# Removing the separate semaphore for consumed projection weight pieces, together with new start times and rate for the early step groups

A Trainium2 kernel in raw Bass, reviewed for correctness before it was run.

## The reference

~~~python
import math
import jax, jax.numpy as jnp
from jax import lax
import numpy as np
D_MODEL = 1024
BATCH = 1
SEQ = 512
DEPTH = 2
HEAD_DIM = 64
N_MIXERS = 4
MIX_W = D_MODEL // N_MIXERS
HEADS_PER_MIXER = MIX_W // HEAD_DIM
N_MIX_HEADS = N_MIXERS * HEADS_PER_MIXER
N_IN_PIECES = 11
IN_COLS = N_IN_PIECES * MIX_W
BLOCK = 128
SGU_CHUNK = 128
DILATED_PATTERNS = ((128, 1), (512, 4), (2048, 16))
CONV_WIDTH = 3
PEER_HEADS = 8
PEER_N_KEYS = 128
PEER_N_EXPERTS = PEER_N_KEYS * PEER_N_KEYS
PEER_HALF = 128
PEER_QUERY_DIM = 2 * PEER_HALF
PEER_TOPK = 16
PEER_TOKEN_CHUNK = 128
RMS_EPS = 1e-6
NEG = -1e30
kernel_name = "hybrid_sgu_dilated_conv_stickbreak_peer"
def _rms(x, g):
    xf = x.astype(jnp.float32)
    y = xf * lax.rsqrt(jnp.mean(xf * xf, axis=-1, keepdims=True) + RMS_EPS)
    return (y * g.astype(jnp.float32)).astype(x.dtype)
def _alibi_slopes(n):
    return jnp.asarray(np.array([2.0 ** (-8.0 * (i + 1) / n) for i in range(n)], dtype=np.float32))
def _sgu_mixer(u, v, w_s, b_s, g_v):
    B, S, _ = u.shape
    H, hd, C = HEADS_PER_MIXER, HEAD_DIM, SGU_CHUNK
    u = jax.nn.gelu(u).reshape(B, S, H, hd)
    v = _rms(jax.nn.gelu(v).reshape(B, S, H, hd), g_v.reshape(H, hd))
    v = v.reshape(B, S // C, C, H, hd)
    tril = jnp.tril(jnp.ones((C, C), dtype=bool))
    w = jnp.where(tril[None], w_s, 0.0).astype(v.dtype)
    mixed = jnp.einsum('hts,bcshd->bcthd', w, v) + b_s.T[None, None, :, :, None].astype(v.dtype)
    return (u * mixed.reshape(B, S, H, hd)).reshape(B, S, MIX_W)
def _dilated_pattern(q, k, v, window, dil, slopes):
    B, S, H, hd = q.shape
    L = S // dil
    steps = window // dil
    nb = -(-L // BLOCK)
    Lp = nb * BLOCK
    def to_sub(t):
        return t.reshape(B, L, dil, H, hd).transpose(0, 2, 3, 1, 4)
    pad_q = ((0, 0), (0, 0), (0, 0), (0, Lp - L), (0, 0))
    pad_kv = ((0, 0), (0, 0), (0, 0), (BLOCK, Lp - L), (0, 0))
    qb = jnp.pad(to_sub(q), pad_q).reshape(B, dil, H, nb, BLOCK, hd)
    kb = jnp.pad(to_sub(k), pad_kv).reshape(B, dil, H, nb + 1, BLOCK, hd)
    vb = jnp.pad(to_sub(v), pad_kv).reshape(B, dil, H, nb + 1, BLOCK, hd)
    kband = jnp.concatenate([kb[:, :, :, :-1], kb[:, :, :, 1:]], axis=4)
    vband = jnp.concatenate([vb[:, :, :, :-1], vb[:, :, :, 1:]], axis=4)
    s = jnp.einsum('brhnqd,brhnkd->brhnqk', qb, kband).astype(jnp.float32)
    qi = jnp.arange(BLOCK)
    kj = jnp.arange(2 * BLOCK)
    dist = qi[:, None] + BLOCK - kj[None, :]
    key_pos = jnp.arange(nb)[:, None] * BLOCK - BLOCK + kj[None, :]
    valid = ((dist >= 0) & (dist <= steps))[None] & (key_pos >= 0)[:, None, :]
    s = s - slopes[None, None, :, None, None, None] * (dist * dil).astype(jnp.float32)
    s = jnp.where(valid, s, NEG)
    lse = jax.nn.logsumexp(s, axis=-1)
    p = jnp.exp(s - lse[..., None]).astype(v.dtype)
    o = jnp.einsum('brhnqk,brhnkd->brhnqd', p, vband)
    o = o.reshape(B, dil, H, Lp, hd)[:, :, :, :L].transpose(0, 3, 1, 2, 4).reshape(B, S, H, hd)
    lse = lse.reshape(B, dil, H, Lp)[..., :L].transpose(0, 3, 1, 2).reshape(B, S, H)
    return o, lse
def _dilated_mixer(q, k, v):
    slopes = _alibi_slopes(q.shape[2])
    outs, lses = [], []
    for window, dil in DILATED_PATTERNS:
        o, l = _dilated_pattern(q, k, v, window, dil, slopes)
        outs.append(o)
        lses.append(l)
    w = jax.nn.softmax(jnp.stack(lses, axis=0), axis=0)
    o = jnp.sum(w[..., None].astype(q.dtype) * jnp.stack(outs, axis=0), axis=0)
    return o
def _short_conv_mixer(bg, cg, xt, w):
    y = cg * xt
    y = lax.conv_general_dilated(y, w[:, None, :].astype(y.dtype), window_strides=(1,),
                                 padding=((CONV_WIDTH - 1, 0),),
                                 dimension_numbers=('NWC', 'WIO', 'NWC'),
                                 feature_group_count=MIX_W)
    return bg * y
def _stick_breaking(q, k, v):
    B, S, H, hd = q.shape
    nb = S // BLOCK
    kt = k.transpose(0, 2, 1, 3)
    vt = v.transpose(0, 2, 1, 3)
    qb = q.transpose(0, 2, 1, 3).reshape(B, H, nb, BLOCK, hd).transpose(2, 0, 1, 3, 4)
    spos = jnp.arange(S)
    def block(args):
        qblk, i = args
        z = jnp.einsum('bhqd,bhkd->bhqk', qblk, kt).astype(jnp.float32)
        tpos = i * BLOCK + jnp.arange(BLOCK)
        causal = spos[None, :] < tpos[:, None]
        log_1m = jnp.where(causal, jax.nn.log_sigmoid(-z), 0.0)
        after = lax.cumsum(log_1m, axis=3, reverse=True) - log_1m
        a = jnp.where(causal, jnp.exp(jax.nn.log_sigmoid(z) + after), 0.0)
        return jnp.einsum('bhqk,bhkd->bhqd', a.astype(vt.dtype), vt)
    o = lax.map(block, (qb, jnp.arange(nb)))
    return o.transpose(1, 0, 3, 2, 4).reshape(B, S, H, hd)
def _mixer_block(h, w_in, w_sgu, b_sgu, g_sgu_v, g_q_dil, g_k_dil, conv_w,
                 g_q_sb, g_k_sb, g_head_out, w_out):
    B, S, _ = h.shape
    H, hd = HEADS_PER_MIXER, HEAD_DIM
    scale = HEAD_DIM ** -0.5
    proj = h @ w_in
    (su, sv, dq, dk, dv, cb, cc, cx, bq, bk, bv) = jnp.split(proj, N_IN_PIECES, axis=-1)
    heads = lambda t: t.reshape(B, S, H, hd)
    out_a = _sgu_mixer(su, sv, w_sgu, b_sgu, g_sgu_v)
    qd = _rms(heads(dq), g_q_dil) * scale
    kd = _rms(heads(dk), g_k_dil)
    out_b = _dilated_mixer(qd, kd, heads(dv)).reshape(B, S, MIX_W)
    out_c = _short_conv_mixer(cb, cc, cx, conv_w)
    qs = _rms(heads(bq), g_q_sb) * scale
    ks = _rms(heads(bk), g_k_sb)
    out_d = _stick_breaking(qs, ks, heads(bv)).reshape(B, S, MIX_W)
    cat = jnp.concatenate([out_a, out_b, out_c, out_d], axis=-1).reshape(B, S, N_MIX_HEADS, HEAD_DIM)
    cat = _rms(cat, g_head_out.reshape(N_MIX_HEADS, HEAD_DIM)).reshape(B, S, D_MODEL)
    return cat @ w_out
def _peer(h, w_q, sub_keys, u_tab, v_tab):
    B, S, D = h.shape
    C = PEER_TOKEN_CHUNK
    tok = h.reshape(-1, C, D)
    def chunk(xc):
        q = (xc @ w_q).reshape(C, PEER_HEADS, 2, PEER_HALF)
        s = jnp.einsum('thpd,hpkd->thpk', q, sub_keys).astype(jnp.float32)
        sv, si = lax.top_k(s, PEER_TOPK)
        cand = (sv[:, :, 0, :, None] + sv[:, :, 1, None, :]).reshape(C, PEER_HEADS, PEER_TOPK * PEER_TOPK)
        cidx = (si[:, :, 0, :, None] * PEER_N_KEYS + si[:, :, 1, None, :]).reshape(C, PEER_HEADS, PEER_TOPK * PEER_TOPK)
        top, pos = lax.top_k(cand, PEER_TOPK)
        eidx = jnp.take_along_axis(cidx, pos, axis=-1)
        g = jax.nn.softmax(top, axis=-1)
        a = jnp.einsum('thkd,td->thk', u_tab[eidx], xc).astype(jnp.float32)
        w = (g * jax.nn.gelu(a)).astype(xc.dtype)
        return jnp.einsum('thk,thkd->td', w, v_tab[eidx])
    return lax.map(chunk, tok).reshape(B, S, D)
def setup_inputs(seed: int = 0) -> dict:
    key = jax.random.key(seed)
    ks = jax.random.split(key, 20)
    f32 = jnp.float32
    nrm = lambda k, shape, s: jax.random.normal(k, shape, f32) * s
    gain = lambda k, shape: 1.0 + 0.02 * jax.random.normal(k, shape, f32)
    return {
        "x": jax.random.normal(ks[0], (BATCH, SEQ, D_MODEL), f32),
        "g_mix_norm": gain(ks[1], (DEPTH, D_MODEL)),
        "w_in": nrm(ks[2], (DEPTH, D_MODEL, IN_COLS), D_MODEL ** -0.5),
        "w_sgu": nrm(ks[3], (DEPTH, HEADS_PER_MIXER, SGU_CHUNK, SGU_CHUNK), SGU_CHUNK ** -0.5),
        "b_sgu": gain(ks[4], (DEPTH, HEADS_PER_MIXER, SGU_CHUNK)),
        "g_sgu_v": gain(ks[5], (DEPTH, MIX_W)),
        "g_q_dil": gain(ks[6], (DEPTH, HEAD_DIM)),
        "g_k_dil": gain(ks[7], (DEPTH, HEAD_DIM)),
        "conv_w": nrm(ks[8], (DEPTH, CONV_WIDTH, MIX_W), CONV_WIDTH ** -0.5),
        "g_q_sb": gain(ks[9], (DEPTH, HEAD_DIM)),
        "g_k_sb": gain(ks[10], (DEPTH, HEAD_DIM)),
        "g_head_out": gain(ks[11], (DEPTH, D_MODEL)),
        "w_out": nrm(ks[12], (DEPTH, D_MODEL, D_MODEL), D_MODEL ** -0.5),
        "g_ffn_norm": gain(ks[13], (DEPTH, D_MODEL)),
        "w_peer_q": nrm(ks[14], (DEPTH, D_MODEL, PEER_HEADS * PEER_QUERY_DIM), D_MODEL ** -0.5),
        "peer_sub_keys": nrm(ks[15], (DEPTH, PEER_HEADS, 2, PEER_N_KEYS, PEER_HALF), PEER_HALF ** -0.5),
        "peer_u": nrm(ks[16], (DEPTH, PEER_N_EXPERTS, D_MODEL), D_MODEL ** -0.5),
        "peer_v": nrm(ks[17], (DEPTH, PEER_N_EXPERTS, D_MODEL), PEER_HEADS ** -0.5),
    }
def reference(x, g_mix_norm, w_in, w_sgu, b_sgu, g_sgu_v, g_q_dil, g_k_dil, conv_w,
              g_q_sb, g_k_sb, g_head_out, w_out, g_ffn_norm, w_peer_q, peer_sub_keys,
              peer_u, peer_v):
    for l in range(DEPTH):
        h = _rms(x, g_mix_norm[l])
        x = x + _mixer_block(h, w_in[l], w_sgu[l], b_sgu[l], g_sgu_v[l], g_q_dil[l], g_k_dil[l],
                             conv_w[l], g_q_sb[l], g_k_sb[l], g_head_out[l], w_out[l])
        h = _rms(x, g_ffn_norm[l])
        x = x + _peer(h, w_peer_q[l], peer_sub_keys[l], peer_u[l], peer_v[l])
    return x
_drawn_inputs = setup_inputs
def setup_inputs(seed=0):
    import zlib
    import numpy as np
    out = dict(_drawn_inputs(seed))
    spreads = {}
    factors = {'b_sgu': 4.161,
     'g_sgu_v': 3.565,
     'g_q_dil': 2.987,
     'g_k_dil': 2.895,
     'g_q_sb': 3.794,
     'g_k_sb': 3.767}
    for name, (base, spread) in spreads.items():
        noise = np.random.default_rng([zlib.crc32(name.encode()), seed]).standard_normal(out[name].shape)
        drawn = base * np.exp(spread * noise) if base else spread * noise
        out[name] = __import__('jax').numpy.asarray(drawn.astype(out[name].dtype))
    for name, factor in factors.items():
        out[name] = (out[name] * factor).astype(out[name].dtype)
    return out
~~~

## The kernel before

This version passed the check below.

Parts that the change does not touch are left out, as marked.

~~~python
from contextlib import ExitStack
import numpy as np
import concourse.bass as bass
from concourse import mybir
F32 = mybir.dt.float32
U32 = mybir.dt.uint32
I32 = mybir.dt.int32
ALU = mybir.AluOpType
ACT = mybir.ActivationFunctionType
AX = mybir.AxisListType
P = 128
D = 1024
SEQ = 512
DEPTH = 2
NC = SEQ // P
STEPS = DEPTH * NC
KD = D // P
H, HD = 4, 64
MW = H * HD
PW = 256
N_IN, N_OUT, N_Q = 11, D // PW, 8
PIECES = N_IN + N_OUT + N_Q
PH, TOPK = 8, 16
SLOTS = PH * TOPK
HEADS = STEPS * PH
EPS = 1e-6
NEG = -1e30
FAR = 1e33
SLOPES = [2.0 ** (-8.0 * (h + 1) / H) for h in range(H)]
LOWEST = -3.0e38
ROOT_MAGIC = 0x5F3759DF
NEWTON = 4
IN_ORDER = [2, 3, 8, 9, 4, 10, 0, 1, 5, 6, 7]
DV, BV, SU, SV, CB = 4, 5, 6, 7, 8
NB = 12
W_EARLY = 12
NW = 2
ND = 4
NS = 3
GROUPS = [((0,), -90, 1.0, 1.0), ((1,), 22, 0.85, 1.05), ((2, 3), 131, 0.64, 1.2), ((4, 5), 336, 0.9, 1.3),
          ((6, 7), 594, 0.9, 1.5)]
GROUP_OF = {s: steps for steps, *_ in GROUPS for s in steps}
def mixer_parts(s, at):
    p = [("act", at + t, part, 0) for t, part in
         ((10, "v squares"), (19, "conv taken"), (46, "cat squares"), (49, "catT"))]
    p += [("pe", at + t, part, 0) for t, part in ((18, "conv"), (21, "sgu"), (44, "stick out"), (48, "catT"))]
    p += [("dve", at + t, part, 0) for t, part in
          ((11, "sgu in"), (15, "conv"), (19.5, "dil out"), (22, "sgu"), (45, "stick out"), (47, "cat"))]
    for h in range(H):
        o = at + 4 * h
        p += [("pe", o, "scores", h), ("dve", o + 1, "bias", h), ("act", o + 2, "dil exp", h),
              ("dve", o + 3, "weigh", h), ("pe", o + 4, "dil T", h), ("act", o + 5, "dil taken", h),
              ("pe", o + 6, "dil out", h)]
    for i in range(s % NC + 1):
        o = at + 20 + 6 * i
        p += [("pe", o, "logits", i), ("act", o + 1, "logits", i), ("dve", o + 2, "softplus", i),
              ("pe", o + 3, "sums", i), ("dve", o + 4, "exponent", i), ("act", o + 5, "stick exp", i)]
    return p
def top_parts(at):
    return [("pe", at, "key scores"), ("act", at + 0.5, "key scores"), ("dve", at + 1, "top keys"),
            ("dve", at + 2, "top pairs"), ("act", at + 3, "gate exp"), ("dve", at + 4, "gate")]
def front_parts(steps):
    p, a, n = [], steps[0], len(steps)
    def add(parts, s):
        p.extend((eng, t, part, s, i) for eng, t, part, i in parts)
    for j, s in enumerate(steps):
        o = 4 * j
        add([("act", o, "norm1", 0), ("dve", o + 1, "norm1", 0), ("pe", o + 2, "hT1", 0), ("act", o + 3, "hT1", 0)], s)
    start = 4 * n
    for i in range(N_IN):
        o = start + 2 * n * i
        add([("pe", o, "piece", i), ("act", o + n, "piece", i)], a)
    for j, s in enumerate(steps):
        o = start + 8 * n + 6 * j
        add([("act", o, "qk squares", 0), ("dve", o + 1, "qk", 0), ("pe", o + 3, "qk", 0), ("act", o + 4, "qk taken", 0)], s)
    mix = 18 if n == 1 else 50
    for j, s in enumerate(steps):
        add(mixer_parts(s, mix + 50 * j), s)
    out = mix + 50 * n
    for i in range(N_OUT):
        add([("pe", out + 1.5 * n * i, "piece", N_IN + i), ("dve", out + 1.5 * n * i + n, "out", i)], a)
    second = out + 6 * n - 1
    for j, s in enumerate(steps):
        o = second + 4 * j
        add([("act", o, "norm2", 0), ("dve", o + 1, "norm2", 0), ("pe", o + 2, "hT2", 0), ("act", o + 3, "hT2", 0)], s)
    top = second + 4 * n
    for h in range(PH):
        o = top + (5 * n - n // 2) * h
        add([("pe", o, "piece", N_IN + N_OUT + h), ("act", o + n, "queries", h)], a)
        for j, s in enumerate(steps):
            p.extend((eng, t, part, s, h) for eng, t, part in top_parts(o + n + 1 + 4 * j))
    return p, top
def part_tables():
    tables = {"act": [], "pe": [], "dve": []}
    for steps, start, rate, top_rate in GROUPS:
        parts, top = front_parts(steps)
        for eng, t, part, s, i in parts:
            tables[eng].append((start + rate * min(t, top) + top_rate * max(t - top, 0), part, s, i))
    return {eng: sorted(rows, key=lambda row: row[0]) for eng, rows in tables.items()}
PARTS = part_tables()
FIRST_SLOT = int(min(row[0] for rows in PARTS.values() for row in rows)) - 1
def at_slot(eng, slot):
    return [row[1:] for row in PARTS[eng] if slot <= row[0] < slot + 1]
def numbers(eng, *names):
    rows = [row[1:] for row in PARTS[eng] if row[1] in names]
    return {row: n for n, row in enumerate(rows)}
PIECE_NO = {(s, i): n for (_, s, i), n in numbers("pe", "piece").items()}
PIECE_LIST = list(PIECE_NO)
TOP_NO = {(s, h): n for (_, s, h), n in numbers("dve", "top pairs").items()}
QUERY_NO = {(s, h): n for (_, s, h), n in numbers("act", "queries").items()}
NORM_NO = {(part, s): n for (part, s, _), n in numbers("dve", "norm1", "qk", "sgu in", "cat", "norm2").items()}
NORMED_NO = {(part, s): n for (part, s, _), n in numbers("dve", "norm1", "cat", "norm2").items()}
PSO_NO = {key: n for n, key in enumerate(
    k for k in numbers("pe", "dil out", "sgu", "sums", "stick out") if k[0] != "dil out" or k[2] == 0)}
PSS_LIST = list(numbers("pe", "scores", "logits", "key scores"))
HN_LIST = [(part, s) for part, s, _ in numbers("dve", "norm1", "qk", "sgu in", "cat", "norm2")]
BATCH_NO, _batches = {}, 0
for _part, _s, _i in numbers("pe", "hT1", "qk", "dil T", "conv", "catT", "hT2"):
# ... lines 119 to 122 left out
BUSY_ROWS = {J: (1, 3, 5, 7, 9, 11, 13, 15) for J in range(8, 15)}
# ... lines 124 to 132 left out
C_ID, C_TRI, C_ONE, C_DELTA = 0, P, 2 * P, 3 * P
C_MULT = C_DELTA + SEQ
C_STRICT = C_MULT + SEQ
C_NEG = C_STRICT + P
C_TRIL = C_NEG + P
C_IOTA = C_TRIL + P
C_WIDTH = C_IOTA + TOPK
# ... lines 140 to 164 left out
def trunk(nc, x_in, cst_in, w_in, w_out, w_q, subkeys, w_sgu, b_sgu, conv_w, g_mix, g_head, g_ffn,
# ... lines 166 to 168 left out
    at = {g: q for q, g in enumerate(plan)}
    with ExitStack() as ctx:
        def sb(name, shape, dt=F32):
            return ctx.enter_context(nc.sbuf_tensor(name, shape, dt))
        def ps(name, shape):
            return ctx.enter_context(nc.psum_tensor(name, shape, F32))
        def sem(name):
            return ctx.enter_context(nc.semaphore(name))
        x = sb("x", [P, NC, D])
        ring = sb("ring", [P, NB, D])
        wr = sb("wr", [P, NW, KD, PW])
        cst = sb("cst", [P, C_WIDTH])
        gain_f = sb("gain_f", [P, D])
        gain_t = sb("gain_t", [P, 2, KD])
        g64 = sb("g64", [P, 4, HD])
        gsv = sb("gsv", [P, MW])
        sgw = sb("sgw", [P, H, P])
        sgb = sb("sgb", [P, H])
        cvw = sb("cvw", [P, 2, 3])
        sub = sb("sub", [P, 2 * PH, P])
        hn = sb("hn", [P, D])
        hT = sb("hT", [P, KD, 2 * P])
        htok = sb("htok", [P, NS, D])
        tm = sb("tm", [P, 2, 6, MW])
        fm = sb("fm", [P, 3, 2, 2, P])
        vd = sb("vd", [P, NC, MW])
        vs = sb("vs", [P, NC, MW])
        kdT = sb("kdT", [P, 2, SEQ])
        ksT = sb("ksT", [P, 2, SEQ])
        qdT = sb("qdT", [P, 2, 2, P])
        qsT = sb("qsT", [P, 2, 2, P])
        sq = hn
        cat = sb("cat", [P, 4, MW])
        prob = sb("prob", [P, 2, SEQ])
        probT = sb("probT", [P, 2, SEQ])
        zs, soft = prob, probT
        later = sb("later", [P, SEQ])
        stick = sb("stick", [P, NC, SEQ])
        yc = sb("yc", [P, 2, P + 2])
        cv = sb("cv", [P, 2, P])
        ss = sb("ss", [P, 16])
        rs = sb("rs", [P, 16])
        nt = sb("nt", [P, 2, 16])
        nmax = sb("nmax", [P, H])
        den = sb("den", [P, H])
        rden = sb("rden", [P, H])
        qT = sb("qT", [P, 2, 2, 2 * P])
        sc = sb("sc", [P, 2, 2, P])
        sc2 = sb("sc2", [P, 2 * P])
        sv = sb("sv", [P, 2, TOPK])
        si = sb("si", [P, 2, TOPK], U32)
        cand = sb("cand", [P, TOPK, TOPK])
        top = sb("top", [P, TOPK])
        pos = sb("pos", [P, 3, TOPK], U32)
        hot = sb("hot", [P, 2, TOPK, TOPK])
        pick = sb("pick", [P, 2, TOPK])
        idx = sb("idx", [P, NS, SLOTS], I32)
        gate = sb("gate", [P, NS, SLOTS])
        gsum = sb("gsum", [P, 1])
        rsum = sb("rsum", [P, 1])
        adot = sb("adot", [P, SLOTS])
        gl = sb("gl", [P, TOPK])
        wgt = sb("wgt", [P, 2, TOPK])
        diag = sb("diag", [P, ND, P])
        psY = ps("psY", [P, D])
        psP = ps("psP", [P, 2, 512])
        psT = ps("psT", [P, 2, 512])
        psS = ps("psS", [P, 512])
        psO = ps("psO", [P, 512])
        ident = cst[:, C_ID:C_ID + P]
        one = cst[:, C_ONE:C_ONE + 1]
        s_cst = sem("s_cst")
        s_x = [sem(f"s_x{c}") for c in range(NC)]
        s_par = sem("params_loaded")
        s_late = sem("late_params_loaded")
        w_landed = [sem(f"w_landed{i}") for i in range(NW)]
        we_landed = [sem(f"we_landed{i}") for i in range(NB // 2)]
        g_landed = [sem(f"g_landed{i}") for i in range(NB)]
        piece_used = sem("piece_used")
        piece_ready = sem("piece_ready")
        psp_act = sem("psp_act")
        psp_dve = sem("psp_dve")
        tp_ready = sem("tp_ready")
        tp_taken = sem("tp_taken")
        sumsq = sem("sumsq")
        normed = sem("normed")
        qk_done = sem("qk_done")
        scored = sem("scored")
        biased = sem("biased")
        expd = sem("expd")
        weighed = sem("weighed")
        dil_out = sem("dil_out")
        z_half = sem("z_half")
        z_ready = sem("z_ready")
        z_taken = sem("z_taken")
        softed = sem("softed")
        sum_ready = sem("sum_ready")
        lesser = sem("lesser")
        sticked = sem("sticked")
        sb_out = sem("sb_out")
        pso_free = sem("pso_free")
        sgu_in = sem("sgu_in")
        sgu_out = sem("sgu_out")
        conv_done = sem("conv_done")
        cat_sq = sem("cat_sq")
        x_mixed = sem("x_mixed")
        s_scores = sem("s_scores")
        s_taken = sem("s_taken")
        top_exp = sem("top_exp")
        idx_ready = sem("idx_ready")
        gate_ready = sem("gate_ready")
        qk_squared = sem("qk_squared")
        v_squared = sem("v_squared")
        cat_squared = sem("cat_squared")
        dotted = sem("dotted")
        a_gelu = sem("a_gelu")
        w_ready = sem("w_ready")
        diag_ready = sem("diag_ready")
        v_used = sem("v_used")
        vx_used = sem("vx_used")
        x_done = sem("x_done")
        s_out = sem("s_out")
        dve_chain, act_chain = sem("dve_chain"), sem("act_chain")
        def uses_before(s):
            return sum(t % NC + 1 for t in range(s))
        def piece_at(G):
            if G < W_EARLY:
                n = NB // 2
                return (ring[:, 2 * (G % n):2 * (G % n) + 2].rearrange("p a (k w) -> p (a k) w", w=PW),
                        we_landed[G % n], 16 * (G // n + 1), G - n + 1)
            return wr[:, G % NW], w_landed[G % NW], 16 * ((G - W_EARLY) // NW + 1), G - NW + 1 if G >= W_EARLY + NW else 0
        def psp_sem(i):
            return psp_dve if N_IN <= i < N_IN + N_OUT else psp_act
        def psp_freed(G):
            freed = psp_sem(PIECE_LIST[G][1])
            return freed, sum(psp_sem(i) is freed for _, i in PIECE_LIST[:G + 1])
        def hn_free(part, s):
            n = HN_LIST.index((part, s))
            if n == 0:
                return None
            part, s = HN_LIST[n - 1]
            if part == "sgu in":
                return sumsq, NORM_NO["sgu in", s] + 1
            return tp_ready, BATCH_NO[{"norm1": "hT1", "qk": "qk", "cat": "catT", "norm2": "hT2"}[part], s, 0] + 2
        def pss_free(part, s, i):
            n = PSS_LIST.index((part, s, i))
            if n == 0:
                return None
            part, s, i = PSS_LIST[n - 1]
            return {"scores": (biased, H * s + i + 1), "logits": (z_taken, uses_before(s) + i + 1),
                    "key scores": (s_taken, TOP_NO.get((s, i), 0) + 1)}[part]
        def wait_for(eng, what):
            if what is not None:
                eng.wait_ge(*what)
        block = ctx.enter_context(nc.Block())
        @block.sync
        def _(sp):
            def parameters(l):
                for dst, src in ((gain_t[:, 0], g_mix), (gain_t[:, 1], g_head), (sgb, b_sgu), (cvw, conv_w)):
                    sp.dma_start(dst[:], src[l]).then_inc(s_par, 16)
                for dst, g in ((g64[:, 0], g_qd), (g64[:, 1], g_kd), (g64[:, 2], g_qs), (g64[:, 3], g_ks), (gsv, g_sgu)):
                    sp.dma_start(dst[:], g[l].partition_broadcast(P)).then_inc(s_par, 16)
            def late_parameters(l):
                sp.dma_start(sgw[:], w_sgu[l]).then_inc(s_late, 16)
                sp.dma_start(gain_f[:], g_ffn[l].partition_broadcast(P)).then_inc(s_late, 16)
                sp.dma_start(sub[:], subkeys[l]).then_inc(s_late, 16)
            sp.dma_start(x[:, 0], x_in[0:P]).then_inc(s_x[0], 16)
            sp.dma_start(cst[:], cst_in).then_inc(s_cst, 16)
            parameters(0)
            for G, (s, i) in enumerate(PIECE_LIST):
                l = s // NC
                if (s, i) == (NC, 0):
                    sp.wait_ge(idx_ready, PH * s)
                    parameters(l)
                    late_parameters(l)
                if G == NB // 2:
                    late_parameters(0)
                    for c in range(1, NC):
                        sp.dma_start(x[:, c], x_in[c * P:(c + 1) * P]).then_inc(s_x[c], 16)
                place, there, _, used = piece_at(G)
                if used > 0:
                    sp.wait_ge(piece_used, used)
                src = w_in[l, i] if i < N_IN else w_out[l, i - N_IN] if i < N_IN + N_OUT else w_q[l, i - N_IN - N_OUT]
                sp.dma_start(place, src).then_inc(there, 16)
            for c in range(NC):
                sp.wait_ge(x_done, STEPS - NC + c + 1)
                sp.dma_start(out[c * P:(c + 1) * P], x[:, c]).then_inc(s_out, 16)
            sp.wait_ge(s_out, 16 * NC)
        N_PAR, N_LATE = 9 * 16, 3 * 16
        @block.gpsimd
        def _(pool):
            for q, (kind, J, k) in enumerate(plan):
                s, h = divmod(J, PH)
                if kind == "u" and k == 0:
                    pool.wait_ge(idx_ready, TOP_NO[s, h] + 1)
                    if J == 0:
                        pool.wait_ge(piece_used, W_EARLY)
                if q >= NB:
                    k0, J0, i0 = plan[q - NB]
                    if k0 == "u":
                        pool.wait_ge(dotted, TOPK * J0 + i0 + 1)
                    else:
                        by, m = V_NO[J0, i0]
                        pool.wait_ge(vx_used if by else v_used, m + 1)
                table = (tables_u if kind == "u" else tables_v)[s // NC]
                n = h * TOPK + k
                pool.indirect_dma_start(out=ring[:, q % NB], out_offset=None, in_=table,
                                        in_offset=bass.IndirectOffsetOnAxis(ap=idx[:, s % NS, n:n + 1], axis=0)
                                        ).then_inc(g_landed[q % NB], 16)
        def landed(eng, g):
            q = at[g]
            eng.wait_ge(g_landed[q % NB], 16 * (q // NB + 1))
        @block.scalar
        def _(act):
            made = [0]
            def link(ins):
                made[0] += 1
                ins.then_inc(act_chain, 1)
                act.wait_ge(act_chain, made[0])
            def take_batch(b, dst, width=512):
                act.wait_ge(tp_ready, b + 1)
                nc.scalar.activation(dst, psT[:, b % 2, :width], ACT.Copy).then_inc(tp_taken, 1)
            def row_sumsq(s):
                l, c = divmod(s, NC)
                link(nc.scalar.activation(sq[:], x[:, c], ACT.Square, accum_out=ss[:, 0:1]))
                act.sem_inc(sumsq, 1)
            def take_hT(part, s, first, gain):
                j, G = GROUP_OF[s].index(s), PIECE_NO[GROUP_OF[s][0], first]
                o = slice(j * P, (j + 1) * P)
                if G:
                    act.wait_ge(piece_used, G)
                for b in range(2):
                    n = BATCH_NO[part, s, 0] + b
                    act.wait_ge(tp_ready, n + 1)
                    if gain is None:
                        last = nc.scalar.activation(hT[:, 4 * b:4 * b + 4, o],
                                                    psT[:, n % 2].rearrange("p (k t) -> p k t", t=P), ACT.Copy)
                    else:
                        for k in range(4):
                            last = nc.scalar.activation(hT[:, 4 * b + k, o], psT[:, n % 2, k * P:(k + 1) * P], ACT.Copy,
                                                        scale=gain_t[:, gain, 4 * b + k:4 * b + k + 1])
                    last.then_inc(tp_taken, 1)
            def front(s, part, i):
                l, c = divmod(s, NC)
                j = GROUP_OF[s].index(s)
                if part == "norm1":
                    if s == 0:
                        act.wait_ge(s_cst, 16)
                    if c == 0:
                        act.wait_ge(s_par, N_PAR * (l + 1))
                    act.wait_ge(s_x[c], 16)
                    if l:
                        act.wait_ge(x_done, s - NC + 1)
                    wait_for(act, hn_free("norm1", s))
                    row_sumsq(s)
                elif part == "hT1":
                    take_hT("hT1", s, 0, 0)
                elif part == "piece":
                    G, n = PIECE_NO[s, i], len(GROUP_OF[s])
                    act.wait_ge(piece_ready, G + 1)
                    if i == 0 and s:
                        act.wait_ge(cat_sq, s)
                    src = psP[:, G % 2, :n * PW].rearrange("p (j w) -> p j w", j=n)
                    if i < 4:
                        dst = tm[:, :n, i]
                    elif i in (DV, BV):
                        dst = (vd if i == DV else vs)[:, c:c + n]
                        if l:
                            act.wait_ge(sb_out, NC * l)
                    elif i in (SU, SV):
                        dst = tm[:, :n, 4 + i - SU]
                    else:
                        src = psP[:, G % 2, :n * PW].rearrange("p (b j t) -> p b j t", b=2, j=n)
                        dst = fm[:, i - CB, :, :n]
                    nc.scalar.activation(dst, src, ACT.Gelu_apprx_tanh if i in (SU, SV) else ACT.Copy).then_inc(psp_act, 1)
                elif part == "qk squares":
                    wait_for(act, hn_free("qk", s))
                    act.wait_ge(*psp_freed(PIECE_NO[GROUP_OF[s][0], 3]))
                    nc.scalar.activation(sq[:], tm[:, j, 0:4].rearrange("p a b -> p (a b)"), ACT.Square).then_inc(qk_squared, 1)
                elif part == "qk taken":
                    for m, (dq, dk) in enumerate(((qdT, kdT), (qsT, ksT))):
                        n = BATCH_NO["qk", s, 0] + m
                        act.wait_ge(tp_ready, n + 1)
                        v = psT[:, n % 2].rearrange("p (a b) -> p a b", a=4)
                        nc.scalar.activation(dq[:, j], v[:, 0:2], ACT.Copy)
                        nc.scalar.activation(dk[:, :, c * P:(c + 1) * P], v[:, 2:4], ACT.Copy).then_inc(tp_taken, 1)
                elif part == "v squares":
                    wait_for(act, hn_free("sgu in", s))
                    act.wait_ge(*psp_freed(PIECE_NO[GROUP_OF[s][0], SV]))
                    nc.scalar.activation(sq[:, :MW], tm[:, j, 5], ACT.Square).then_inc(v_squared, 1)
                elif part == "dil exp":
                    w = (c + 1) * P
                    act.wait_ge(biased, H * s + i + 1)
                    nc.scalar.activation(prob[:, i % 2, :w], prob[:, i % 2, :w], ACT.Exp,
                                         bias=nmax[:, i:i + 1]).then_inc(expd, 1)
                elif part == "dil taken":
                    w = (c + 1) * P
                    if i >= 2:
                        act.wait_ge(dil_out, H * s + i - 1)
                    elif s:
                        act.wait_ge(sticked, uses_before(s))
                        act.wait_ge(sum_ready, uses_before(s))
                    take_batch(BATCH_NO["dil T", s, i], probT[:, i % 2, :w], w)
                elif part == "logits":
                    if i > c:
                        return
                    u = uses_before(s) + i
                    act.wait_ge(z_ready, u + 1)
                    if i == 0:
# ... lines 478 to 500 left out
                    wait_for(act, hn_free("cat", s))
                    nc.scalar.activation(sq[:], cat[:].rearrange("p a b -> p (a b)"), ACT.Square).then_inc(cat_squared, 1)
                elif part == "catT":
                    take_hT("catT", s, N_IN, 1)
                elif part == "norm2":
                    wait_for(act, hn_free("norm2", s))
                    act.wait_ge(x_mixed, s + 1)
                    row_sumsq(s)
                elif part == "hT2":
                    take_hT("hT2", s, N_IN + N_OUT, None)
                elif part == "queries":
                    G, n, Q = PIECE_NO[s, N_IN + N_OUT + i], len(GROUP_OF[s]), QUERY_NO[s, i]
                    act.wait_ge(piece_ready, G + 1)
                    if Q >= 2:
                        s0, h0 = list(QUERY_NO)[Q - 2]
                        act.wait_ge(s_scores, TOP_NO[GROUP_OF[s0][-1], h0] + 1)
                    nc.scalar.activation(qT[:, Q % 2, :, :n * P], psP[:, G % 2, :n * PW].rearrange("p (b t) -> p b t", b=2),
                                         ACT.Copy).then_inc(psp_act, 1)
                elif part == "key scores":
                    T = TOP_NO[s, i]
                    if T >= 2:
                        act.wait_ge(idx_ready, T - 1)
                    act.wait_ge(s_scores, T + 1)
                    nc.scalar.activation(sc[:, T % 2].rearrange("p a b -> p (a b)"), psS[:, :2 * P],
                                         ACT.Copy).then_inc(s_taken, 1)
                elif part == "gate exp":
                    T = TOP_NO[s, i]
                    act.wait_ge(idx_ready, T + 1)
                    if T:
                        act.wait_ge(gate_ready, T)
                    g = gate[:, s % NS, i * TOPK:(i + 1) * TOPK]
                    nc.scalar.activation(g, g, ACT.Exp, accum_out=gsum[:]).then_inc(top_exp, 1)
            for slot in range(FIRST_SLOT, 0):
                for part, s, i in at_slot("act", slot):
                    front(s, part, i)
            for J in range(HEADS + 1):
                for k in range(TOPK):
                    by, m = V_NO.get((J - 1, k), (1, 0))
                    if by == 0:
                        act.wait_ge(w_ready, J)
                        if m >= ND:
                            act.wait_ge(v_used, m - ND + 1)
                        nc.scalar.activation(diag[:, m % ND], ident, ACT.Copy,
                                             scale=wgt[:, (J - 1) % 2, k:k + 1]).then_inc(diag_ready, 1)
                    for part, s, i in at_slot("act", J * TOPK + k):
                        front(s, part, i)
                if J < HEADS:
                    act.wait_ge(dotted, TOPK * (J + 1))
                    if J:
                        act.wait_ge(w_ready, J)
                    nc.scalar.activation(gl[:], adot[:, J % PH * TOPK:(J % PH + 1) * TOPK],
                                         ACT.Gelu_apprx_tanh).then_inc(a_gelu, 1)
        @block.tensor
        def _(pe):
            def transposes(b, srcs):
                if b >= 2:
                    pe.wait_ge(tp_taken, b - 1)
                for i, src in enumerate(srcs):
                    last = nc.tensor.transpose(psT[:, b % 2, i * P:(i + 1) * P], src, ident)
                last.then_inc(tp_ready, 1)
            def project(s, i):
                G, n = PIECE_NO[s, i], len(GROUP_OF[s])
                w, there, value, _ = piece_at(G)
                pe.wait_ge(there, value)
                if G >= 2:
                    pe.wait_ge(*psp_freed(G - 2))
                bank = psP[:, G % 2]
                if CB <= i < N_IN or i >= N_IN + N_OUT:
                    for b in range(2):
                        for k in range(KD):
                            last = nc.tensor.matmul(bank[:, b * n * P:(b + 1) * n * P], w[:, k, b * P:(b + 1) * P],
                                                    hT[:, k, :n * P], start=(k == 0), stop=(k == KD - 1))
                else:
                    for j in range(n):
                        for k in range(KD):
                            last = nc.tensor.matmul(bank[:, j * PW:(j + 1) * PW], hT[:, k, j * P:(j + 1) * P], w[:, k],
                                                    start=(k == 0), stop=(k == KD - 1))
                last.then_inc(piece_ready, 1)
                pe.wait_ge(piece_ready, G + 1)
                pe.sem_inc(piece_used, 1)
            def score(s, h):
                l, c = divmod(s, NC)
                j = GROUP_OF[s].index(s)
                if h == 0:
                    pe.wait_ge(tp_taken, BATCH_NO["qk", s, 0] + 2)
                wait_for(pe, pss_free("scores", s, h))
                r = slice(HD * (h % 2), HD * (h % 2) + HD)
                nc.tensor.matmul(psS[:, :(c + 1) * P], qdT[r, j, h // 2], kdT[r, h // 2, :(c + 1) * P],
                                 start=True, stop=True).then_inc(scored, 1)
            def logits(s, i):
                l, c = divmod(s, NC)
                u = uses_before(s) + i
                j = GROUP_OF[s].index(s)
                wait_for(pe, pss_free("logits", s, i))
                kc = c - i
                for h in (0, 2, 1, 3):
                    if h == 1:
                        last.then_inc(z_half, 1)
                        pe.wait_ge(z_half, u + 1)
                    r = slice(HD * (h % 2), HD * (h % 2) + HD)
                    last = nc.tensor.matmul(psS[:, h * P:(h + 1) * P], ksT[r, h // 2, kc * P:(kc + 1) * P],
                                            qsT[r, j, h // 2], start=True, stop=True)
                last.then_inc(z_ready, 1)
            def pso_wait(part, s, i):
                if PSO_NO[part, s, i]:
                    pe.wait_ge(pso_free, PSO_NO[part, s, i])
            def front(s, part, i):
                l, c = divmod(s, NC)
                j = GROUP_OF[s].index(s)
                if part in ("hT1", "catT", "hT2"):
                    n = NORMED_NO[{"hT1": "norm1", "catT": "cat", "hT2": "norm2"}[part], s]
                    pe.wait_ge(normed, n + 1)
                    for b in range(2):
                        transposes(BATCH_NO[part, s, 0] + b, [hn[:, (4 * b + k) * P:(4 * b + k + 1) * P] for k in range(4)])
                elif part == "piece":
                    if i in (0, N_IN, N_IN + N_OUT):
                        b = {0: "hT1", N_IN: "catT", N_IN + N_OUT: "hT2"}[i]
                        pe.wait_ge(tp_taken, BATCH_NO[b, GROUP_OF[s][-1], 0] + 2)
                    project(s, i)
                elif part == "qk":
                    pe.wait_ge(qk_done, s + 1)
                    for b in range(2):
                        transposes(BATCH_NO["qk", s, 0] + b, [hn[:, (4 * b + k) * P:(4 * b + k + 1) * P] for k in range(4)])
                elif part == "scores":
                    score(s, i)
                elif part == "dil T":
                    pe.wait_ge(weighed, H * s + i + 1)
                    transposes(BATCH_NO["dil T", s, i], [prob[:, i % 2, b * P:(b + 1) * P] for b in range(c + 1)])
                elif part == "dil out":
                    pe.wait_ge(tp_taken, BATCH_NO["dil T", s, i] + 1)
                    if i == 0:
                        pso_wait("dil out", s, 0)
                        pe.wait_ge(*psp_freed(PIECE_NO[GROUP_OF[s][0], DV]))
                    for j in range(c + 1):
                        last = nc.tensor.matmul(psO[:, i * HD:(i + 1) * HD], probT[:, i % 2, j * P:(j + 1) * P],
                                                vd[:, j, i * HD:(i + 1) * HD], start=(j == 0), stop=(j == c))
                    last.then_inc(dil_out, 1)
                elif part == "logits":
                    if i <= c:
                        logits(s, i)
                elif part == "sums":
                    u = uses_before(s) + i
                    pe.wait_ge(softed, u + 1)
                    pso_wait("sums", s, i)
                    last = nc.tensor.matmul(psO[:], cst[:, C_TRI:C_TRI + P], soft[:, u % 2], start=True, stop=(i == 0))
                    if i:
                        last = nc.tensor.matmul(psO[:], cst[:, C_ONE:C_ONE + P], later[:], start=False, stop=True)
                    last.then_inc(sum_ready, 1)
                elif part == "stick out":
                    pe.wait_ge(sticked, uses_before(s + 1))
                    pso_wait("stick out", s, 0)
                    for h in range(H):
                        for j in range(c + 1):
                            last = nc.tensor.matmul(psO[:, h * HD:(h + 1) * HD], stick[:, j, h * P:(h + 1) * P],
                                                    vs[:, j, h * HD:(h + 1) * HD], start=(j == 0), stop=(j == c))
                    last.then_inc(sb_out, 1)
                elif part == "sgu":
                    pe.wait_ge(sgu_in, s + 1)
# ... lines 659 to 697 left out
        def _(dve):
# ... lines 699 to 736 left out
            def front(s, part, i):
# ... lines 738 to 854 left out
                elif part == "out":
                    G, n = PIECE_NO[s, N_IN + i], len(GROUP_OF[s])
                    dve.wait_ge(piece_ready, G + 1)
                    xs = x[:, c:c + n, i * PW:(i + 1) * PW]
                    v.tensor_tensor(xs, xs, psP[:, G % 2, :n * PW].rearrange("p (j w) -> p j w", j=n),
# ... lines 860 to 867 left out
                elif part == "top keys":
                    T = TOP_NO[s, i]
# ... lines 870 to 897 left out
                if part == "stick out":
                    dve.wait_ge(tp_taken, BATCH_NO["conv", s, 0] + 1)
                    dve.wait_ge(pso_free, PSO_NO["stick out", s, 0] + 1)
                    dve.sem_inc(cat_sq, 1)
                if part == "out" and i == N_OUT - 1:
                    dve.wait_ge(psp_dve, psp_freed(PIECE_NO[s, N_IN + i])[1])
                    dve.sem_inc(x_mixed, len(GROUP_OF[s]))
            def add_peer(s):
                dve.wait_ge(v_used, v_rows(PH * (s + 1), 0))
# ... lines 907 to 941 left out
def kernel(x, g_mix_norm, w_in, w_sgu, b_sgu, g_sgu_v, g_q_dil, g_k_dil, conv_w, g_q_sb, g_k_sb, g_head_out,
# ... lines 943 to 968 left out
    for name, a in ins.items():
        a = np.ascontiguousarray(a)
        arrays["in_" + name] = a
        args.append(nc.dram_tensor("in_" + name, a.shape, mybir.dt.from_np(a.dtype), kind="ExternalInput").ap())
    args.append(nc.dram_tensor("out", (SEQ, D), F32, kind="ExternalOutput").ap())
# ... lines 974 to 977 left out
~~~

## The change

The tensor engine used to wait for each projection piece to finish and then raise a second semaphore, `piece_used`, so that weight slots and `hT` could be reused. The last matmul of a piece already raises `piece_ready` on completion, so that one count can serve the consumers of the result and the owners of the operands alike. Dropping the self-wait lets the tensor engine go straight on to its next part. The static schedule is retuned with it: group 1 starts at slot 20, and group 2 starts at slot 128 with rate 0.67.

~~~diff
--- before.py
+++ after.py
@@ -36,9 +36,9 @@
 W_EARLY = 12
 NW = 2
 ND = 4
 NS = 3
-GROUPS = [((0,), -90, 1.0, 1.0), ((1,), 22, 0.85, 1.05), ((2, 3), 131, 0.64, 1.2), ((4, 5), 336, 0.9, 1.3),
+GROUPS = [((0,), -90, 1.0, 1.0), ((1,), 20, 0.85, 1.05), ((2, 3), 128, 0.67, 1.2), ((4, 5), 336, 0.9, 1.3),
           ((6, 7), 594, 0.9, 1.5)]
 GROUP_OF = {s: steps for steps, *_ in GROUPS for s in steps}
 def mixer_parts(s, at):
     p = [("act", at + t, part, 0) for t, part in
@@ -243,9 +243,8 @@
         s_late = sem("late_params_loaded")
         w_landed = [sem(f"w_landed{i}") for i in range(NW)]
         we_landed = [sem(f"we_landed{i}") for i in range(NB // 2)]
         g_landed = [sem(f"g_landed{i}") for i in range(NB)]
-        piece_used = sem("piece_used")
         piece_ready = sem("piece_ready")
         psp_act = sem("psp_act")
         psp_dve = sem("psp_dve")
         tp_ready = sem("tp_ready")
@@ -346,9 +345,9 @@
                     for c in range(1, NC):
                         sp.dma_start(x[:, c], x_in[c * P:(c + 1) * P]).then_inc(s_x[c], 16)
                 place, there, _, used = piece_at(G)
                 if used > 0:
-                    sp.wait_ge(piece_used, used)
+                    sp.wait_ge(piece_ready, used)
                 src = w_in[l, i] if i < N_IN else w_out[l, i - N_IN] if i < N_IN + N_OUT else w_q[l, i - N_IN - N_OUT]
                 sp.dma_start(place, src).then_inc(there, 16)
             for c in range(NC):
                 sp.wait_ge(x_done, STEPS - NC + c + 1)
@@ -361,9 +360,9 @@
                 s, h = divmod(J, PH)
                 if kind == "u" and k == 0:
                     pool.wait_ge(idx_ready, TOP_NO[s, h] + 1)
                     if J == 0:
-                        pool.wait_ge(piece_used, W_EARLY)
+                        pool.wait_ge(piece_ready, W_EARLY)
                 if q >= NB:
                     k0, J0, i0 = plan[q - NB]
                     if k0 == "u":
                         pool.wait_ge(dotted, TOPK * J0 + i0 + 1)
@@ -395,9 +394,9 @@
             def take_hT(part, s, first, gain):
                 j, G = GROUP_OF[s].index(s), PIECE_NO[GROUP_OF[s][0], first]
                 o = slice(j * P, (j + 1) * P)
                 if G:
-                    act.wait_ge(piece_used, G)
+                    act.wait_ge(piece_ready, G)
                 for b in range(2):
                     n = BATCH_NO[part, s, 0] + b
                     act.wait_ge(tp_ready, n + 1)
                     if gain is None:
@@ -575,10 +574,8 @@
                         for k in range(KD):
                             last = nc.tensor.matmul(bank[:, j * PW:(j + 1) * PW], hT[:, k, j * P:(j + 1) * P], w[:, k],
                                                     start=(k == 0), stop=(k == KD - 1))
                 last.then_inc(piece_ready, 1)
-                pe.wait_ge(piece_ready, G + 1)
-                pe.sem_inc(piece_used, 1)
             def score(s, h):
                 l, c = divmod(s, NC)
                 j = GROUP_OF[s].index(s)
                 if h == 0:
~~~

## The check

The check is the build for the chip, then a run in the instruction-level simulator with its race detector on. The run must end, and the outputs must be finite and agree with the reference within bounds. The ways it can end:

A. it passes
B. a data race: two accesses to the same memory (SBUF, PSUM or DRAM) that nothing orders, a PSUM bank conflict among them
C. a semaphore race: a wait that different increments can meet, or an increment or clear that is not ordered with a wait and can change what the wait sees
D. deadlock or hang: instructions wait on each other for ever, whether the build finds the cycle, the simulator stops, or the run times out
E. NaN or inf turns up in an output or on the way
F. wrong values: finite, but they differ from the reference by more than the check allows
G. a read of memory that was never written or still holds another tile's data, or an access out of bounds
H. the build refuses the kernel: no space, an operand or instruction that the hardware rules do not allow, or a check of the builder such as low-precision accumulation
I. the chip stops the program with an error

## The review, before the run

**What `piece_ready` means.** It rises only at `last.then_inc(piece_ready, 1)`, once per piece, in `PIECE_LIST` order. The Trainium skill's TensorE page says matmuls start and complete in program order, so `piece_ready >= n` means that pieces 0..n-1 have read their weights and `hT`. The kernel already relies on this elsewhere. `hn_free` lets `hn` be overwritten on `tp_ready`, which only the last of four transposes raises. Two batches also raise `tp_ready` back to back with no self-wait between them. The new use has the same shape, with one incrementing engine.

**Weight slots.**
- Early pieces: G reuses the ring pair of G-6 and waits for G-5, which is piece G-6 complete.
- From G = 14: `wr[G % 2]` waits for G-1, which is piece G-2 complete.
- Pool waits for 12 before gathering into `ring`, so all early pieces are read. Their weight loads are ordered too, because PE waited on `we_landed`.

**hT.** `take_hT` waits for `piece_ready >= G`, with G the first piece that will read the new contents. For step 0 G is 0 and no wait is needed. `catT` of step 0 waits for 11. `hT1` of step 1 waits for 23.

**PSUM.** Piece G still waits for `psp_freed(G - 2)`, and readers still wait for `piece_ready`. The self-wait did not separate row tiles sharing a bank. Pieces use all 128 rows in `psP`; the 64-row matmuls go to `psS`, where `z_half` and `pss_free` remain.

**Schedule, groups 0 and 1.** The order really changes here.
- PE is now `hT1(1)` 21.7, last query piece of step 0 at 22, piece (1,0) 23.4, key scores (0,7) 24. Previously `hT1(1)` came at 23.7, after that query piece.
- ACT is now `norm1` 20, `hT1` 22.55, `queries` (0,7) 23, piece (1,0) 24.25, key scores 24.5.
- ACT `hT1` waits for the PE piece at 22. That piece waits for query 5, taken at 13, and follows transposes fed by DVE at 20.85 and ACT at 20. No cycle forms.
- `psp_act` order still equals piece order: `queries` (0,7) is increment 19 and piece (1,0) is 20. Piece (1,1) waits for 19.
- DVE `norm1(1)` now falls between top keys and top pairs of (0,6). The declared tiles do not overlap (`hn`, `ss`, `rs`, `nt` against `sc`, `sv`, `si`, `cand`).

**Schedule, groups 1 to 3.** Group 1 ends with DVE `gate` at 128.5, and group 2 `norm1` on DVE is at 128.67. Group 2 ends near 330, before 336. Scaling by one rate keeps order inside the group, so the mixed ACT and DVE increments of `sumsq` keep their order. The first expert indices of step 2 come at 247.2 instead of 245.2. They are needed at 256, with a gather lead of about six slots for twelve ring rows.

**Least trust: slots that begin a head.** ACT may wait for `w_ready` before its front parts there. A DVE front part depending on ACT in that slot would deadlock if DVE formed the weights later. The new times create such pairs, among them:
- slot 128: `norm1` at 128.0 and 128.67;
- slot 144: `qk` at 144.08 and 144.75;
- slot 192: `cat` at 192.32 and 192.99;
- slot 256: key scores at 256.23 and top keys at 256.83.

The weight code is not shown. The passing version already had this shape at slot 336 (336.0 and 336.9, head 21, row 0). `BUSY_ROWS` names other rows for heads 8 to 14, but row 0 is not among them.

**Other items.** Every visible `piece_used` is replaced; a hidden use would stop the build. Shapes, dtypes and arithmetic are unchanged, so values should not move.

A 0.76, B 0.05, C 0.04, D 0.10, E 0.01, F 0.01, G 0.01, H 0.02, I 0.00

Forecast: A

## The result

The version passed the check.

## An earlier try

An earlier version of this change failed with a data race:

~~~text
PsumBankConflict: PSUM bank conflict (core 0): PE WRITE(psP) and the earlier Activation READ(psP) both use PSUM bank 3, partitions 0-31, and nothing orders them: the earlier instruction is Activation instruction #92 and engine PE is only synchronized with Activation instructions through #91. Two engines may not access one 2048-byte PSUM bank within the same 32-partition quadrant at the same time, reads included and whether or not their bytes overlap (here partitions 0-127 on Activation and 0-127 on PE): the bank is one single-ported RAM per partition and the hardware does not arbitrate. On trn2 the NEFF runs to completion and NRT reports TRAINIUM_NC_ERROR_TYPE_PSUM_COLLISION (NRT_EXEC_COMPLETED_WITH_ERR, code 1004), a colliding read can return corrupted data and a colliding Activation or DVE write is mostly dropped; measured for every pairing of a PE write, an Activation read or write and a DVE read or write in one block, clean across quadrants and across banks. Order the two with a semaphore wait, or put them on different banks. (neuron-cc's scheduler fences such pairs, in a pass concourse does not run; Tile serializes the accesses to each PSUM bank.)
[cut]
~~~

From that version to this one:

~~~diff
--- before.py
+++ after.py
@@ -31,19 +31,19 @@
 ROOT_MAGIC = 0x5F3759DF
 NEWTON = 4
 IN_ORDER = [2, 3, 8, 9, 4, 10, 0, 1, 5, 6, 7]
 DV, BV, SU, SV, CB = 4, 5, 6, 7, 8
 NB = 12
 W_EARLY = 12
 NW = 2
 ND = 4
 NS = 3
-GROUPS = [((0,), -90, 1.0, 1.0), ((1,), 17, 0.85, 1.05), ((2, 3), 125, 0.67, 1.2), ((4, 5), 336, 0.9, 1.3),
+GROUPS = [((0,), -90, 1.0, 1.0), ((1,), 20, 0.85, 1.05), ((2, 3), 128, 0.67, 1.2), ((4, 5), 336, 0.9, 1.3),
           ((6, 7), 594, 0.9, 1.5)]
 GROUP_OF = {s: steps for steps, *_ in GROUPS for s in steps}
 def mixer_parts(s, at):
     p = [("act", at + t, part, 0) for t, part in
          ((10, "v squares"), (19, "conv taken"), (46, "cat squares"), (49, "catT"))]
     p += [("pe", at + t, part, 0) for t, part in ((18, "conv"), (21, "sgu"), (44, "stick out"), (48, "catT"))]
     p += [("dve", at + t, part, 0) for t, part in
           ((11, "sgu in"), (15, "conv"), (19.5, "dil out"), (22, "sgu"), (45, "stick out"), (47, "cat"))]
     for h in range(H):
@@ -238,19 +238,18 @@
         ident = cst[:, C_ID:C_ID + P]
         one = cst[:, C_ONE:C_ONE + 1]
         s_cst = sem("s_cst")
         s_x = [sem(f"s_x{c}") for c in range(NC)]
         s_par = sem("params_loaded")
         s_late = sem("late_params_loaded")
         w_landed = [sem(f"w_landed{i}") for i in range(NW)]
         we_landed = [sem(f"we_landed{i}") for i in range(NB // 2)]
         g_landed = [sem(f"g_landed{i}") for i in range(NB)]
-        piece_used = sem("piece_used")
         piece_ready = sem("piece_ready")
         psp_act = sem("psp_act")
         psp_dve = sem("psp_dve")
         tp_ready = sem("tp_ready")
         tp_taken = sem("tp_taken")
         sumsq = sem("sumsq")
         normed = sem("normed")
         qk_done = sem("qk_done")
         scored = sem("scored")
@@ -341,34 +340,34 @@
                     sp.wait_ge(idx_ready, PH * s)
                     parameters(l)
                     late_parameters(l)
                 if G == NB // 2:
                     late_parameters(0)
                     for c in range(1, NC):
                         sp.dma_start(x[:, c], x_in[c * P:(c + 1) * P]).then_inc(s_x[c], 16)
                 place, there, _, used = piece_at(G)
                 if used > 0:
-                    sp.wait_ge(piece_used, used)
+                    sp.wait_ge(piece_ready, used)
                 src = w_in[l, i] if i < N_IN else w_out[l, i - N_IN] if i < N_IN + N_OUT else w_q[l, i - N_IN - N_OUT]
                 sp.dma_start(place, src).then_inc(there, 16)
             for c in range(NC):
                 sp.wait_ge(x_done, STEPS - NC + c + 1)
                 sp.dma_start(out[c * P:(c + 1) * P], x[:, c]).then_inc(s_out, 16)
             sp.wait_ge(s_out, 16 * NC)
         N_PAR, N_LATE = 9 * 16, 3 * 16
         @block.gpsimd
         def _(pool):
             for q, (kind, J, k) in enumerate(plan):
                 s, h = divmod(J, PH)
                 if kind == "u" and k == 0:
                     pool.wait_ge(idx_ready, TOP_NO[s, h] + 1)
                     if J == 0:
-                        pool.wait_ge(piece_used, W_EARLY)
+                        pool.wait_ge(piece_ready, W_EARLY)
                 if q >= NB:
                     k0, J0, i0 = plan[q - NB]
                     if k0 == "u":
                         pool.wait_ge(dotted, TOPK * J0 + i0 + 1)
                     else:
                         by, m = V_NO[J0, i0]
                         pool.wait_ge(vx_used if by else v_used, m + 1)
                 table = (tables_u if kind == "u" else tables_v)[s // NC]
                 n = h * TOPK + k
@@ -390,19 +389,19 @@
                 nc.scalar.activation(dst, psT[:, b % 2, :width], ACT.Copy).then_inc(tp_taken, 1)
             def row_sumsq(s):
                 l, c = divmod(s, NC)
                 link(nc.scalar.activation(sq[:], x[:, c], ACT.Square, accum_out=ss[:, 0:1]))
                 act.sem_inc(sumsq, 1)
             def take_hT(part, s, first, gain):
                 j, G = GROUP_OF[s].index(s), PIECE_NO[GROUP_OF[s][0], first]
                 o = slice(j * P, (j + 1) * P)
                 if G:
-                    act.wait_ge(piece_used, G)
+                    act.wait_ge(piece_ready, G)
                 for b in range(2):
                     n = BATCH_NO[part, s, 0] + b
                     act.wait_ge(tp_ready, n + 1)
                     if gain is None:
                         last = nc.scalar.activation(hT[:, 4 * b:4 * b + 4, o],
                                                     psT[:, n % 2].rearrange("p (k t) -> p k t", t=P), ACT.Copy)
                     else:
                         for k in range(4):
                             last = nc.scalar.activation(hT[:, 4 * b + k, o], psT[:, n % 2, k * P:(k + 1) * P], ACT.Copy,
@@ -570,20 +569,18 @@
                         for k in range(KD):
                             last = nc.tensor.matmul(bank[:, b * n * P:(b + 1) * n * P], w[:, k, b * P:(b + 1) * P],
                                                     hT[:, k, :n * P], start=(k == 0), stop=(k == KD - 1))
                 else:
                     for j in range(n):
                         for k in range(KD):
                             last = nc.tensor.matmul(bank[:, j * PW:(j + 1) * PW], hT[:, k, j * P:(j + 1) * P], w[:, k],
                                                     start=(k == 0), stop=(k == KD - 1))
                 last.then_inc(piece_ready, 1)
-                pe.wait_ge(piece_ready, G + 1)
-                pe.sem_inc(piece_used, 1)
             def score(s, h):
                 l, c = divmod(s, NC)
                 j = GROUP_OF[s].index(s)
                 if h == 0:
                     pe.wait_ge(tp_taken, BATCH_NO["qk", s, 0] + 2)
                 wait_for(pe, pss_free("scores", s, h))
                 r = slice(HD * (h % 2), HD * (h % 2) + HD)
                 nc.tensor.matmul(psS[:, :(c + 1) * P], qdT[r, j, h // 2], kdT[r, h // 2, :(c + 1) * P],
                                  start=True, stop=True).then_inc(scored, 1)
~~~

## Why

Two things changed together: the start times of the early groups, and which semaphore guards the weights and `hT`. The earlier try, which failed, differs from this version in both. The numbers place its fault in the start times.

**Bank reuse in `psP`.** Piece G waits for `psp_freed(G - 2)`. For input and query pieces that value counts increments of `psp_act` in the order of `PIECE_LIST`, which is the tensor engine's order. ScalarE raises the semaphore in its own order. The scheme counts on the two orders agreeing.

Step 0's last query piece is at PE slot -90 + 77 + 35 = 22, and its `queries` is at ACT slot 23. With group 1 starting at 20 and rate 0.85:
- piece (1,0) is at PE 23.4 and ACT 24.25;
- piece (1,1) is at PE 25.1.

The order is therefore query 7, (1,0), (1,1) on both engines. ScalarE makes 11 + 8 = 19 increments for step 0. Piece (1,1), which takes query 7's bank, waits for 19, and `queries` (0,7) raises it.

**What 17 did.** PE had (1,0) at 20.4, query 7 at 22, (1,1) at 22.1 and (1,2) at 23.8. ACT had (1,0) at 21.25, (1,1) at 22.95 and `queries` (0,7) at 23. Query 7 became piece 23, and its freed value was 20. ScalarE reached 20 by taking (1,1).

Piece (1,2), number 25, has the same parity as piece 23. It could therefore be written while `queries` still read that bank. The message names a PE write and an ACT read of `psP` in bank 3. If banks follow declaration order, `psY` holds 0 and 1, and an odd piece of `psP` lies in bank 3. The printed instruction numbers are not counted out here, because lines are left out.

**`hT`.** `take_hT` for step 1 waits for the number of piece (1,0). Now that is 23, so query 7, number 22, has read `hT` first. With start 17 the value was 22, and query 7 came later. It would have read step 1's `hT`, a wrong value behind the race that was reported (not run).

A start of 18 would put (1,0) at PE 21.4, still before 22. ACT would then have (1,0) at 22.25, `queries` at 23 and (1,1) at 23.95, so the bank counts would agree while query 7 took the wrong `hT` (not run).

**The merged semaphore.** `last.then_inc(piece_ready, 1)` fires when a piece's last matmul completes. The removed lines waited for that same count and then raised `piece_used`, so value n means the same n pieces in both. Every old wait keeps its number: `used` on sync, `W_EARLY` on gpsimd, G on scalar. The Trainium skill's TensorE page says matmuls start and complete in program order, so earlier reads of weights and `hT` are covered. A count one too low would let a load or `take_hT` overwrite operands still being read.

**Group 2.** Group 1's last query piece is at 20 + 65.45 + 36.75 = 122.2, and piece (2,0) is at 128 + 5.36 = 133.36, so these do not cross. Group 2 ends near 330, before 336. One increasing map per group keeps the order inside it.

**Not settled.** The new times with `piece_used` kept, and the old times without it, were not run. No run shows a gain in speed.

## On a chip

The pass leaves the real timing and any gain in speed open, since no chip run is shown. Reuse of weights and `hT` after `piece_ready` rests on matmuls completing in program order, which the skill's TensorE page reports from traces. The order on `psP` rests on the waits in the code.

## The review in hindsight

The forecast was right, and two steps decided it. The first was "`psp_act` order still equals piece order", with increments 19 and 20 worked out. The second was "`hT1` of step 1 waits for 23". These are the orders that the earlier start of 17 breaks. The reading of `piece_ready` as covering all earlier pieces was also sound.

One point of ranking can be questioned, though the pass does not show it wrong. The place given least trust was the slots that begin a head, where a deadlock was feared. The overlap of groups 0 and 1 got a clean verdict, with its slots printed but with no word on how small the margin is. Piece (1,0) lies only 1.4 slots behind query 7 on the tensor engine. The review could have said that `psp_freed` assumes the same order of pieces on both engines, that `take_hT` assumes that no piece of the next group comes before the last query piece, and that no printed line checks either.

## What to carry to other kernels

Where one engine counts on a semaphore in its own order and another raises it, recompute both orders whenever a static schedule moves, above all where two groups overlap. A count can be met by the wrong increment, and the wait then protects the wrong buffer, as the earlier try showed. Before merging away a second semaphore that a producer raises after waiting for its own first one, check that every wait keeps its number, that the increment sits on the last instruction, that this engine completes such instructions in program order, and that nothing else relied on the removed self-wait.
